# Residual layer stack with gated mixing, stick-breaking attention and gated linear attention

A Trainium2 kernel in raw Bass, and a series of changes to it. Each change is traced through the code, then its result is given.

The kernel keeps activations in SBUF tiles of 512 columns and streams weights from HBM in quads, with each operand and each weight held as a rounded `hi` half and a remainder `lo` half. The tensor engine multiplies and transposes into PSUM banks. The scalar engine rounds, squares and applies activations, and the vector engine subtracts remainders and does the elementwise work. In the last mixing stage the tensor, scalar and vector engines walk one event list, `MIXER`, which interleaves projection tiles with stick-breaking attention steps (`z`, `sp`, `tri`, `pv`) and linear-attention events (`fg`, `turn_k`, `kv`, `o`, `ms`, `gated`). Counting semaphores order the engines: `aux2_filled` and `aux2_read` hand the bank `aux[2]` back and forth in the order of `AUX2`, while `value`, `act_hi` and `operand` pass a finished tile through its split.

## The inputs

The reference program's inputs, by name, type and shape:

~~~text
x: float32 [1, 512, 1024]
norm_mix_g: float32 [1, 1024]
w_in: float32 [1, 1024, 7168]
b_gate: float32 [1, 2048]
norm_v_g: float32 [1, 1024]
w_s: float32 [1, 8, 128, 128]
b_s: float32 [1, 8, 128]
conv_w: float32 [1, 3, 1024]
w_proj_a: float32 [1, 1024, 1024]
w_proj_b: float32 [1, 1024, 1024]
w_out: float32 [1, 1024, 1024]
norm_ff_g: float32 [1, 1024]
w_ff1: float32 [1, 1024, 4096]
w_ff2: float32 [1, 4096, 1024]
norm_final_g: float32 [1024]
c_2: float32 [1, 1024]
w_ada_2: float32 [1, 1024, 6144]
b_ada_2: float32 [1, 6144]
g_norm1_2: float32 [1, 1024]
w_in_2: float32 [1, 1024, 3088]
w_fg2_2: float32 [1, 16, 256]
b_fg2_2: float32 [1, 256]
g_gla_out_2: float32 [1, 512]
w_out_2: float32 [1, 1024, 1024]
g_norm2_2: float32 [1, 1024]
w_up_2: float32 [1, 1024, 5632]
w_conv_2: float32 [1, 3, 5632]
b_conv_2: float32 [1, 5632]
w_down_2: float32 [1, 2816, 1024]
g_final_2: float32 [1024]
~~~

## The kernel

This version passes the check below. Parts that the changes do not touch are left out, as marked.

~~~python
from contextlib import ExitStack
import concourse.bass as bass
from concourse import mybir
P = 128
S = 512
D = 1024
KT = D // P
UNIT = 256
NBLK = S // P
EPS = 1e-6
F2 = 2816
SB_HEADS, SB_DIM = 8, 64
GLA_HEADS, DK, DV, CHUNK = 4, 64, 128, 64
NCH = S // CHUNK
RANK = 16
TAU = 16.0
NMOD = 6
F32 = mybir.dt.float32
F32R = mybir.dt.float32r
BF16 = mybir.dt.bfloat16
ALU = mybir.AluOpType
ACT = mybir.ActivationFunctionType
QUADS = [("v", 2), ("u", 2), ("ga", 2), ("pa", 2), ("cg", 2), ("xs", 2), ("bg", 2), ("gb", 2), ("pb", 2),
         ("out", 2), ("ff", 16), ("w2", 6), ("out2", 2), ("mlp", 12), ("last_up", 3), ("last_down", 2)]
FIRST = {}
for _name, _n in QUADS:
    FIRST[_name] = sum(n for _, n in QUADS[:len(FIRST)])
NQ = sum(n for _, n in QUADS)
OPERANDS = [("n1", 8), ("u", 8), ("bg", 8), ("pb", 8), ("n2", 8), ("ff", 32), ("n3", 8), ("gla", 4),
            ("n4", 8), ("mlp", 16), ("last", 6)]
MADE = {}
for _name, _n in OPERANDS:
    MADE[_name] = sum(n for _, n in OPERANDS[:len(MADE)])
VALUES = [(name, n) for name, n in OPERANDS if name not in ("bg", "n2")] + [("final", 8)]
VALUED = {}
for _name, _n in VALUES:
    VALUED[_name] = sum(n for _, n in VALUES[:len(VALUED)])
C_NMIX, C_BGATE, C_NV, C_CONV, C_NFF, C_C, C_NFIN = 0, 8, 24, 32, 56, 64, 72
C_BADA, C_G1, C_BFG, C_GGLA, C_G2, C_GFIN = 128, 176, 184, 186, 190, 198
C_WCONV, C_BCONV = 256, 388
F2T = 2 * F2 // P
ADA = 3 * P
HEADS_AT_ONCE = 2
PARTS = 4
ITEMS = [[(2, 0), (3, 2 * P)], [(1, 0)], [(0, 0)]]
N_ITEMS = len(ITEMS) * SB_HEADS // HEADS_AT_ONCE
TILE_KINDS = [("v", 4), ("q", 2), ("k", 2), ("gk", 2), ("gv", 4), ("q", 2), ("k", 2), ("gq", 2), ("gg", 4)]
MIX_TILES = []
for _name, _n in TILE_KINDS:
    _seen = sum(kind == _name for kind, _ in MIX_TILES)
    MIX_TILES += [(_name, _seen + m) for m in range(_n)]
MIX_TILE = {kind: t for t, kind in enumerate(MIX_TILES)}
Z_BOUND = 40.0
def mixer_schedule():
    attend = {(8, 0): 0, (9, 0): 1, (10, 1): 2, (11, 2): 3, (13, 0): 4, (14, 2): 5, (17, 0): 6, (17, 3): 7, (18, 3): 8,
              (19, 3): 9, (20, 3): 10, (21, 3): 11, (22, 3): 12, (23, 3): 13}
    others = {(9, 2): [("k_dec", 0)], (9, 3): [("turn_k", 0)], (10, 2): [("k_dec", 1)], (10, 3): [("turn_k", 1)],
              (11, 1): [("turn_gv", 0)], (12, 1): [("turn_gv", 1)], (13, 1): [("turn_gv", 2)], (14, 1): [("turn_gv", 3)],
              (15, 0): [("kv", 0)], (15, 2): [("kv", 1)], (16, 0): [("kv", 2)], (16, 2): [("kv", 3)],
              (19, 1): [("o", 0)], (20, 0): [("o", 1)], (20, 1): [("ms", 0)], (20, 2): [("ms", 1)],
              (21, 0): [("o", 2)], (21, 1): [("o", 3)], (21, 2): [("ms", 2)], (22, 0): [("ms", 3)],
              (22, 1): [("gated", 0), ("gated", 1)]}
    order = [("tile", 0)]
    for t in range(1, 4):
        order += [("tile", t), ("turn_v", t - 1)]
    order += [("tile", 4), ("turn_v", 3), ("fg", 0), ("tile", 5), ("fg", 1), ("tile", 6), ("fg", 2), ("tile", 7)]
    shaped = []
    for t in range(8, 24):
        for part in range(PARTS):
            order.append(("part", (t, part * KT // PARTS, (part + 1) * KT // PARTS)))
            if shaped:
                order.append(("sp", shaped.pop()))
            order += others.get((t, part), [])
            step = attend.get((t, part))
            if step is not None:
                if step < N_ITEMS:
                    order.append(("z", step))
                    shaped.append(step)
                if 1 <= step <= N_ITEMS:
                    order.append(("tri", step - 1))
                if step >= 2:
                    order.append(("pv", step - 2))
    order += [("gated", 2), ("gated", 3)]
    return order
MIXER = mixer_schedule()
AUX2 = {e: n for n, e in enumerate(e for e in MIXER if e[0] in ("turn_v", "fg", "turn_k", "turn_gv", "kv", "o", "ms"))}
def item(m):
    pair, kind = m // len(ITEMS), m % len(ITEMS)
    blocks = [(i, P * i, S - P * i, c0) for i, c0 in ITEMS[kind]]
    return pair, kind, blocks, sum(width for _, _, width, _ in blocks)
def build(nc, a, out):
    ctx = ExitStack()
    with ctx:
        def sb(name, cols, dt=F32, parts=P):
            return ctx.enter_context(nc.sbuf_tensor(name, [parts, cols], dt))
        def sem(name):
            return ctx.enter_context(nc.semaphore(name))
        scratch = ExitStack()
        under_hi0 = scratch.enter_context(nc.sbuf_tensor("under_hi0", [P, KT * S], F32))
        under_lo0 = scratch.enter_context(nc.sbuf_tensor("under_lo0", [P, KT * S], F32))
        scratch.close()
# ... lines 102 to 105 left out
        OP = [(hi0, lo0), (hi1, lo1)]
# ... lines 107 to 138 left out
        def banks(name, n):
            return ctx.enter_context(nc.psum_tensor(name, [P, n * S], F32))[:, :]
# ... lines 141 to 144 left out
        Z = [two_aux, two_banks]
        gq = [mixw[:, p * S:(p + 1) * S] for p in range(2)]
        gk = [mixb[:, p * S:(p + 1) * S] for p in range(2)]
        gate_y = [under_hi0[:, (4 + p) * S:(5 + p) * S] for p in range(2)]
        gate_e = [under_hi0[:, (6 + p) * S:(7 + p) * S] for p in range(2)]
        states = under_hi0[:, 4 * S:8 * S]
        k_tok = under_lo0[:, 4 * S:6 * S]
        gf_t = yb[0:RANK, S:2 * S]
        wfg = yb[0:RANK, 0:2 * P]
        E = [shared[:, 2 * j * S:2 * (j + 1) * S] for j in range(3)]
        later = [None, ssum[:, :], under_lo0[:, 6 * S:6 * S + 6 * P]]
        ada_raw = shared[:, 0:KT * ADA]
        v_tok = kept[:, 0:4 * S]
        gv_tok = kept[:, 4 * S:8 * S]
        vec_rows = shared[:, 0:4 * P]
        ws_rows = kept[:, 1024:2048]
        ssum3 = yb[:, 2 * S:3 * S]
        one = ones[:, 0:1]
        sq3 = [yb[:, S:2 * S], yb[:, 3 * S:4 * S]]
        scaled = [tA[0][:, :], tA[1][:, :], gk[0], gk[1]]
        mean_w, eps_sq = (columns2[:, n:n + 1] for n in range(2))
        def tb(j):
            return tB[:, j * S:(j + 1) * S]
        X_BANKS = [aux[3], ps[3], ps[2], ps[1]]
        def tile(buf, n):
            return buf[:, bass.ds(n * S, S)]
        def col(c, n=1):
            return table[:, bass.ds(c, n)]
        vec_loaded, late_loaded, ws_loaded, small_loaded = (
            sem(n) for n in ("vec_loaded", "late_loaded", "ws_loaded", "small_loaded"))
        x_loaded = [sem(f"x_loaded{c}") for c in range(4)]
        consts, masks_begun = sem("consts"), sem("masks_begun")
        rows_turned, table_kept, ws_turned, ws_kept, x_turned, x_kept = (
            sem(n) for n in ("rows_turned", "table_kept", "ws_turned", "ws_kept", "x_turned", "x_kept"))
        c_ready, gain2_done = sem("c_ready"), sem("gain2_done")
        raw_landed = [sem(f"raw_landed{j}") for j in range(2)]
        w_hi_done, w_lo_done, tile_done = sem("w_hi_done"), sem("w_lo_done"), sem("tile_done")
        bank_read = [sem(f"bank_read{k}") for k in range(4)]
# ... lines 183 to 204 left out
        F = FIRST
        MIX_Q = F["w2"]
        LAST_K = (F2 - 2 * D) // P
        mixer_columns = [2 * S, 2 * S + UNIT, 0, S, 3 * S + UNIT, 4 * S, 4 * S + UNIT, UNIT, S + UNIT, 3 * S,
                         5 * S, 5 * S + UNIT]
        def heads(buf, c0, width):
            return buf.rearrange("p (e n) -> p e n", e=HEADS_AT_ONCE)[:, :, c0:c0 + width]
        def diagonals(buf, kind):
            if kind == 0:
                return buf.rearrange("p (e b n) -> p e b n", e=HEADS_AT_ONCE, n=2 * P)[:, :, :, 0:P]
            return heads(buf, 0, P)
        def mix_slot(kind):
            t = MIX_TILE[kind]
            return bank_read[t % 4], MIX_Q + t // 4 + 1
        NORM = {name: n for n, name in enumerate(["n1", "n2", "n3", "between", "n4", "final"])}
        SUM = {name: n for n, name in enumerate(["n1", "n2", "between", "n4", "final"])}
        def summed(name, n):
            whole = [m for m in SUM if SUM[m] < SUM[name]]
            return sum(9 if m == "between" else 8 for m in whole) + n
        def rows(w):
            return w.rearrange("(k p) n -> p k n", p=P)
# ... lines 226 to 232 left out
            def unit(q, j, w, row_tile, column, k_tiles=KT):
                if not (isinstance(q, int) and q == 0):
                    sp.wait_ge(w_lo_done, 4 * (q - 1) + 2 * j + 2)
                sp.dma_start(raw[j][:, 0:k_tiles * UNIT].rearrange("p (k n) -> p k n", n=UNIT),
                             rows(w)[:, bass.ds(row_tile, k_tiles), bass.ds(column, UNIT)])\
                  .then_inc(raw_landed[j], 16)
            def columns(q0, w, c0, n=2):
                with sp.Fori(0, n) as i:
                    for j in range(2):
                        unit(q0 + i, j, w, 0, c0 + 2 * UNIT * i + UNIT * j)
# ... lines 243 to 347 left out
            def stream_quad(q, op, ready, k_tiles=KT):
                stream(q, (0, 1), op, ready, k_tiles)
                for k in (2, 3):
                    stream(q, (k,), op, None, k_tiles)
            def made(base):
                return lambda kt: pe.wait_ge(operand, base + kt + 1)
            def quads(name, op, base, n=2):
                with pe.Fori(0, n) as i:
                    stream_quad(F[name] + i, op, made(base))
            def ada_turn(piece):
                pe.wait_ge(ada_step, 1 + KT * piece)
                for m in range(3):
                    mm = pe.matmul(aux[3][:, bass.ds(3 * piece + m, 1)], acc[:, m * P:(m + 1) * P], one,
                                   start=True, stop=True)
                mm.then_inc(ada_turned, 1)
            def quads_and_ada(name, op, base, piece):
                with pe.Fori(0, 2) as i:
                    stream(F[name] + i, (0, 1), op, made(base))
                    ada_turn(piece + i)
                    for k in (2, 3):
                        stream(F[name] + i, (k,), op)
            def turn(dst, src, signal):
                for b in range(NBLK):
                    mm = pe.transpose(dst[:, b * P:(b + 1) * P], src[:, b * P:(b + 1) * P], ident[:, :])
                mm.then_inc(signal, 1)
# ... lines 373 to 396 left out
            def spread_rms(norm, bank=1):
                pe.wait_ge(inv_done, NORM[norm] + 1)
                for b in range(NBLK):
                    mm = pe.matmul(aux[bank][:, b * P:(b + 1) * P],
                                   rms[:, NBLK + b:NBLK + b + 1].to_broadcast([P, P]), ident[:, :], start=True, stop=True)
                mm.then_inc(norm_spread, 1)
# ... lines 403 to 423 left out
            def v_turn(n):
                pe.wait_ge(bank_read[n % 4], n // 4 + 1)
                if n >= 2:
                    pe.wait_ge(v_kept, n - 1)
                turn(aux[n % 2], tb(n % 2), v_turned)
# ... lines 429 to 495 left out
            def fill(event, work):
                if AUX2[event] > 0:
                    pe.wait_ge(aux2_read, AUX2[event])
                work().then_inc(aux2_filled, 1)
            def turn_into_aux2(src):
                for b in range(NBLK):
                    mm = pe.transpose(aux[2][:, b * P:(b + 1) * P], src[:, b * P:(b + 1) * P], ident[:, :])
                return mm
# ... lines 504 to 522 left out
            def read_states(h):
                part = slice(h % 2 * DK, (h % 2 + 1) * DK)
                for n in range(NCH):
                    st = (h // 2 * NCH + n) * DV
                    mm = pe.matmul(aux[2][:, n * CHUNK:(n + 1) * CHUNK], states[part, st:st + DV],
                                   gq[h // 2][part, n * CHUNK:(n + 1) * CHUNK], start=True, stop=True)
                return mm
            def mixer_tile(t, first=0, last=KT):
                stream(MIX_Q + t // 4, (t % 4,), 1, first=first, last=last, free=mix_slot(MIX_TILES[t - 2]), bank=ps[t % 2])
# ... lines 532 to 615 left out
            def mixer_made(kt):
                if kt < 4:
                    pe.wait_ge(attn_lo, kt + 1)
                else:
                    pe.wait_ge(operand, MADE["gla"] + kt - 3)
# ... lines 621 to 642 left out
        def _(act):
# ... lines 644 to 651 left out
            def round_operand(op, n, src, shift=None):
                if shift is None:
                    act.activation(tile(OP[op][0], n), src, ACT.Copy).then_inc(act_hi, 1)
                else:
                    act.activation(tile(OP[op][0], n), src, ACT.Identity, bias=shift).then_inc(act_hi, 1)
            def square(norm, n, slot):
                act.wait_ge(sum_added, summed(norm, max(n, 1)))
                act.activation(tb(slot), tile(x, n), ACT.Square).then_inc(sq_done, 1)
# ... lines 660 to 672 left out
            def load_rows(group, row, v, n):
                act.dma_start(vec[row:row + n, group, :], v.rearrange("(r c) -> r c", c=P))\
                   .then_inc(vec_loaded if group == 0 else late_loaded, 16)
# ... lines 676 to 698 left out
            load_rows(3, 3 * F2T - P, a["b_conv_2"][0], F2T)
            act.activation(gain2[:, :], col(C_NFIN, KT), ACT.Square).then_inc(gain2_done, 1)
            act.wait_ge(gain2_done, 1)
            act.activation(gain2[:, :], gain2[:, :], ACT.Sqrt, bias=epsc[:, :]).then_inc(gain2_done, 1)
            act.activation(cvec[:, :], col(C_C, KT), ACT.Silu).then_inc(c_ready, 1)
            for n in range(8):
                q, k = n // 4, n % 4
                act.wait_ge(tile_done, n + 1)
                if n >= 2:
                    act.wait_ge(v_turned, n - 1)
                act.activation(tb(n % 2), ps[k][:, :], ACT.Gelu).then_inc(bank_read[k], 1)
                weights(q + 1, k)
            for n in range(8):
# ... lines 712 to 725 left out
                if n >= 3:
                    act.wait_ge(value, VALUED["u"] + n - 2)
                    round_operand(1, n - 3, tA[(n - 3) % 2][:, :])
            for n in range(5, 8):
                act.wait_ge(value, VALUED["u"] + n + 1)
                round_operand(1, n, tA[n % 2][:, :])
            def phase(name, work, n=2):
                with act.Fori(0, n) as i:
                    for k in range(4):
                        q = F[name] + i
                        act.wait_ge(tile_done, 4 * q + k + 1)
                        work(4 * i + k, q, k)
                        weights(q + 1, k)
            def sigmoid(c0):
                return lambda n, q, k: act.activation(tile(gates, n), ps[k][:, :], ACT.Sigmoid,
                                                      bias=col(c0 + n)).then_inc(bank_read[k], 1)
            def to_operand(op):
                def work(n, q, k):
                    act.wait_ge(bank_read[k], q + 1)
                    round_operand(op, n, tA[k % 2][:, :])
                return work
            def scale_last_tap(n, q, k):
                act.wait_ge(bank_read[k], q + 1)
                act.activation(tile(gates, n), tA[k % 2][:, :], ACT.Copy, scale=col(C_CONV + 2 * KT + n)).then_inc(tap0, 1)
            def projected(n, q, k):
                act.wait_ge(value, VALUED["pb"] + n + 1)
                round_operand(0, n, tA[k % 2][:, :])
            def square_x(name):
                def work(n, q, k):
                    act.wait_ge(bank_read[k], q + 1)
                    act.wait_ge(sum_added, summed(name, n))
                    act.activation(tb(k % 2), tile(x, n), ACT.Square).then_inc(sq_done, 1)
                return work
            def square_and_round_x(n, q, k):
                act.wait_ge(bank_read[k], q + 1)
                act.wait_ge(sum_added, 9 * SUM["n2"] + n)
                act.activation(tb(k % 2), tile(x, n), ACT.Square).then_inc(sq_done, 1)
                act.activation(tile(OP[1][0], n), tile(x, n), ACT.Copy, scale=col(C_NFF + n)).then_inc(act_hi, 1)
            def keep_rms(name):
                act.wait_ge(norm_spread, NORM[name] + 1)
                act.activation(spread[:, :], aux[1][:, :], ACT.Copy).then_inc(n2_rms_kept, 1)
# ... lines 767 to 777 left out
            def first_layer(c):
                with act.Fori(0, 2) as i:
                    for k in range(4):
# ... lines 781 to 784 left out
                        act.wait_ge(bank_read[k], q + 1)
                        act.activation(tA[k % 2][:, :], tb(k % 2), ACT.Square).then_inc(value, 1)
                        act.wait_ge(value, VALUED["ff"] + n + 1)
                        round_operand(0, 4 * i + k, tA[k % 2][:, :])
            def second_layer(c):
                with act.Fori(0, 2) as i:
                    for k in range(4):
                        weights(F["ff"] + 4 * c + 2 + i + 1, k)
# ... lines 793 to 798 left out
            for n in range(KT):
# ... lines 800 to 803 left out
                act.wait_ge(sum_added, summed("between", n))
                act.activation(tb(k % 2), tile(x, n), ACT.Square).then_inc(sq_done, 1)
                if n < KT - 1:
                    weights(q + 1, k)
            act.wait_ge(small_loaded, 48)
            def low_rank_weights():
                act.activation(hi0[:, 0:KT * RANK], raw_gf[:, :], ACT.Copy).then_inc(gf_hi, 1)
                weights(MIX_Q, 3)
            norm("n3", 1, 0, low_rank_weights, preload=False)
            for event in MIXER:
# ... lines 814 to 818 left out
                if kind == "tile":
# ... lines 820 to 826 left out
                    if what in ("v", "gv"):
                        if m >= 2:
                            act.wait_ge(aux2_filled, AUX2[("turn_" + what, m - 2)] + 1)
                        act.activation(tb(m % 2), src, ACT.Copy).then_inc(bank_read[k], 1)
                    elif what == "q":
                        act.activation(tile(gates, m), src, ACT.Copy, scale=SB_DIM ** -0.5).then_inc(bank_read[k], 1)
# ... lines 833 to 836 left out
                    elif what == "gk":
                        act.activation(gk[m], src, ACT.Copy).then_inc(bank_read[k], 1)
                    else:
                        act.activation(yb[:, m * S:(m + 1) * S], src, ACT.Copy).then_inc(bank_read[k], 1)
                    weights(q + 1, k)
                    if what == "gg" and m % 2 == 1:
                        for g in (m - 1, m):
                            act.wait_ge(*mix_slot(("gg", g)))
                        y = yb[:, (m - 1) * S:(m + 1) * S]
                        act.activation(y, y, ACT.Silu).then_inc(gate_done, 1)
                        if m == 1:
                            act.preload_act_table_set("natural_log_exp_and_others")
                elif kind == "fg" and n > 0:
                    p = n - 1
                    act.wait_ge(g_abs, p + 1)
                    act.activation(gate_e[p], gate_e[p], ACT.Exp, scale=-1.0).then_inc(g_exp, 1)
                    act.wait_ge(g_exp, p + 1)
                    act.activation(gate_e[p], gate_e[p], ACT.Ln, bias=one).then_inc(g_log, 1)
                    act.wait_ge(g_rest, p + 1)
                    act.activation(decay[:, p * NCH:(p + 1) * NCH], gate_e[p][:, CHUNK - 1:S:CHUNK], ACT.Exp,
                                   scale=-1.0 / TAU).then_inc(g_dec, 1)
                    act.activation(gate_y[p], gate_y[p], ACT.Exp, scale=-1.0 / TAU).then_inc(g_dec, 1)
                elif kind == "o":
                    act.wait_ge(aux2_filled, AUX2[event] + 1)
                    if n >= 2:
                        act.wait_ge(g_scaled, n - 1)
                    act.activation(tb(n % 2), aux[2][:, :], ACT.Square).then_inc(o_sq, 1)
                elif kind == "ms":
                    act.wait_ge(aux2_filled, AUX2[event] + 1)
                    act.activation(tb(n % 2), aux[2][:, :], ACT.Ln, bias=epsc[:, :]).then_inc(aux2_read, 1)
                    act.wait_ge(aux2_read, AUX2[event] + 1)
                    act.activation(tb(n % 2), tb(n % 2), ACT.Exp, scale=-0.5).then_inc(g_inv, 1)
                elif kind == "gated":
                    act.wait_ge(value, VALUED["gla"] + n + 1)
                    round_operand(0, 4 + n, scaled[n])
                elif kind == "z":
                    e = heads(E[n % 3], 0, item(n)[3])
                    act.wait_ge(z_low, n + 1)
                    act.activation(e, e, ACT.Exp).then_inc(z_exp, 1)
                    act.wait_ge(z_exp, n + 1)
                    act.activation(e, e, ACT.Ln, bias=one).then_inc(z_log, 1)
                elif kind == "tri":
                    pair, which, blocks, width = item(n)
                    act.wait_ge(tri_done, n + 1)
                    if which < 2:
                        act.wait_ge(later_done, 4 * pair + 2 * which + 2)
                    act.activation(heads(E[n % 3], 0, width), heads(Z[n % 2], 0, width), ACT.Exp).then_inc(w_exp, 1)
                elif kind == "pv" and n % len(ITEMS) == 2:
                    pair = n // len(ITEMS)
                    act.wait_ge(pv_done, n + 1)
                    act.activation(tile(hi0, pair), aux[3][:, :], ACT.Copy).then_inc(attn_hi, 1)
            act.preload_act_table(ACT.Sqrt)
            for n in range(KT):
# ... lines 890 to 894 left out
            def up_tile(q, k, val, n, conv_count, silu_count, value_count):
                ct = val if k < 2 else F2T // 2 + val
                act.activation(yb[:, k * S:(k + 1) * S], ps[k][:, :], ACT.Identity, bias=col(C_BCONV + ct),
                               scale=col(C_WCONV + 2 * F2T + ct)).then_inc(tap0, 1)
                return ct
            def up(q, i, c0, value_base, k_next=KT):
                for k in range(4):
# ... lines 902 to 904 left out
                    if k >= 2:
                        act.wait_ge(bank_read[k], q + 1)
                        act.activation(tb(k - 2), yb[:, k * S:(k + 1) * S], ACT.Silu).then_inc(silu_done, 1)
                        act.wait_ge(value, value_base + k - 1)
                        round_operand(0, 2 * i + k - 2, tA[k - 2][:, :])
            with act.Fori(0, 2) as c:
# ... lines 911 to 929 left out
        def _(dve):
            def weights(q, k, k_tiles=KT):
                dve.wait_ge(w_hi_done, 4 * q + k + 1)
                src = raw[k // 2][:, 0:k_tiles * UNIT].rearrange("p (k n) -> p k n", n=UNIT)
                dve.tensor_tensor(w_lo[k][:, 0:k_tiles * P].rearrange("p (k n) -> p k n", n=P),
                                  src[:, :, k % 2 * P:(k % 2 + 1) * P],
                                  w_hi[k][:, 0:k_tiles * P].bitcast(F32).rearrange("p (k n) -> p k n", n=P),
                                  ALU.subtract).then_inc(w_lo_done, 1)
            def rest(op, n, src, made_before, shift=None, settle=True):
                dve.wait_ge(act_hi, made_before + 1)
                hi, lo = tile(OP[op][0], n).bitcast(F32), tile(OP[op][1], n)
                if shift is None:
                    dve.tensor_tensor(lo, src, hi, ALU.subtract).then_inc(operand, 1)
                else:
                    dve.scalar_tensor_tensor(out=lo, in0=src, scalar=shift, in1=hi, op0=ALU.add,
                                             op1=ALU.subtract).then_inc(operand, 1)
                if settle:
                    dve.wait_ge(operand, made_before + 1)
            def clear_sum():
                dve.memset(ssum[:, :], 0.0).then_inc(sum_added, 1)
            def add_square(name, n, slot):
                count = SUM[name]
                dve.wait_ge(sq_done, 8 * count + n + 1)
                dve.wait_ge(sum_added, summed(name, n + 1))
                dve.tensor_tensor(ssum[:, :], ssum[:, :], tb(slot), ALU.add).then_inc(sum_added, 1)
            def invert_rms(name, meanwhile=None):
                dve.wait_ge(rms_done, NORM[name] + 1)
                dve.reciprocal(rms[:, NBLK:2 * NBLK], rms[:, 0:NBLK]).then_inc(inv_done, 1)
                if meanwhile is not None:
                    meanwhile()
                dve.wait_ge(norm_spread, NORM[name] + 1)
            def norm(name, op, gain, shift=None, meanwhile=None):
                invert_rms(name, meanwhile)
                def split(n):
                    rest(op, n, tA[n % 2][:, :], MADE[name] + n, None if shift is None else mod[:, shift + n:shift + n + 1])
                for n in range(KT):
                    if op is None and n >= 2:
                        dve.wait_ge(out_turned, n - 1)
                    dve.scalar_tensor_tensor(out=tA[n % 2][:, :], in0=tile(x, n), scalar=gain(n), in1=aux[1][:, :],
                                             op0=ALU.mult, op1=ALU.mult).then_inc(value, 1)
                    if op is not None and n >= 1:
                        split(n - 1)
# ... lines 972 to 994 left out
            def keep_v(n):
                dve.wait_ge(v_turned, n + 1)
                dve.tensor_copy(kept[:, :].rearrange("p (b n) -> p b n", b=NBLK)[:, :, n * P:(n + 1) * P],
                                aux[n % 2][:, :].rearrange("p (b n) -> p b n", b=NBLK)).then_inc(v_kept, 1)
            def mixed_value(g):
# ... lines 1000 to 1003 left out
                dve.scalar_tensor_tensor(out=tA[g % 2][:, :].rearrange("p (b n) -> p b n", b=NBLK),
                                         in0=aux[g % 2][:, :].rearrange("p (b n) -> p b n", b=NBLK),
                                         scalar=col(C_NV + g), in1=bias, op0=ALU.mult, op1=ALU.add).then_inc(mix_biased, 1)
                dve.wait_ge(mix_biased, g + 1)
                dve.wait_ge(bank_read[g % 4], F["u"] + g // 4 + 1)
                dve.tensor_tensor(tA[g % 2][:, :], tA[g % 2][:, :], tile(gates, g), ALU.mult).then_inc(value, 1)
                rest(1, g, tA[g % 2][:, :], MADE["u"] + g)
            for n in range(8):
# ... lines 1012 to 1016 left out
            for n in range(8):
# ... lines 1018 to 1020 left out
                if n == 1:
# ... lines 1022 to 1024 left out
                    for b in range(NBLK):
                        dve.tensor_scalar(kept[:, b * D:(b + 1) * D], kept[:, b * D:(b + 1) * D],
                                          stat[:, 2 * NBLK + b:2 * NBLK + b + 1], None, ALU.mult).then_inc(v_normed, 1)
                weights(q + 1, k)
                if n >= 3:
# ... lines 1030 to 1037 left out
            def ada(piece, kts):
# ... lines 1039 to 1041 left out
                for kt in kts:
# ... lines 1043 to 1045 left out
                    else:
                        dve.wait_ge(ada_step, 1 + KT * piece + kt)
                        dve.scalar_tensor_tensor(out=acc[:, :], in0=src, scalar=cvec[:, kt:kt + 1], in1=acc[:, :],
                                                 op0=ALU.mult, op1=ALU.add).then_inc(ada_step, 1)
            ADA_PART = {1: range(0, 4), 2: range(4, KT)}
            def quad(name, i, work, after, piece=None, all_weights=True):
# ... lines 1052 to 1062 left out
            def phase(name, work, after=None, piece=None):
                with dve.Fori(0, 2) as i:
                    quad(name, i, work, after, piece)
            def all_but_last_square(name):
                def work(n, q, k):
                    if n < KT - 1:
                        add_square(name, n, k % 2)
                return work
            def product(dst, src):
                def work(n, q, k):
                    dve.tensor_tensor(dst(n, k), ps[k][:, :], src(n), ALU.mult).then_inc(bank_read[k], 1)
                return work
            def to_value(n, k):
                return tA[k % 2][:, :]
            def taps(n, q, k):
                z, y = tA[k % 2], gates
                for j, (ready, signal) in enumerate(((tap0, tap1), (tap1, tap2))):
# ... lines 1080 to 1082 left out
                    dve.scalar_tensor_tensor(out=yv, in0=z[:, 0:S - d], scalar=col(C_CONV + (1 - j) * KT + n), in1=yv,
                                             op0=ALU.mult, op1=ALU.add).then_inc(signal, 1)
                dve.wait_ge(tap2, n + 1)
            def gate_conv(n, q, k):
                dve.wait_ge(tap2, n + 1)
                product(to_value, lambda m: tile(gates, m))(n, q, k)
            def add_kept(n, q, k):
                dve.wait_ge(bank_read[k], q + 1)
                dve.tensor_tensor(tA[k % 2][:, :], tA[k % 2][:, :], tile(kept, n), ALU.add).then_inc(value, 1)
                rest(0, n, tA[k % 2][:, :], MADE["pb"] + n)
            def grow_x(n, q, k):
                dve.tensor_tensor(tile(x, n), tile(x, n), ps[k][:, :], ALU.add).then_inc(bank_read[k], 1)
# ... lines 1095 to 1103 left out
            def split_x(n):
                dve.wait_ge(act_hi, MADE["n2"] + n + 1)
                dve.scalar_tensor_tensor(out=tile(OP[1][1], n), in0=tile(x, n), scalar=col(C_NFF + n),
                                         in1=tile(OP[1][0], n).bitcast(F32), op0=ALU.mult,
                                         op1=ALU.subtract).then_inc(operand, 1)
            def split_and_sum(n, q, k):
                dve.wait_ge(bank_read[k], q + 1)
                split_x(n)
                all_but_last_square("n2")(n, q, k)
# ... lines 1113 to 1116 left out
            def first_layer(c, i):
                for k in range(4):
                    q, n = F["ff"] + 4 * c + i, 4 * i + k
                    dve.wait_ge(tile_done, 4 * q + k + 1)
                    dve.wait_ge(value, VALUED["ff"] + KT * c + n - 1)
                    dve.scalar_tensor_tensor(out=tb(k % 2), in0=ps[k][:, :], scalar=0.0, in1=spread[:, :],
                                             op0=ALU.max, op1=ALU.mult).then_inc(bank_read[k], 1)
                    if n > 0:
                        rest(0, n - 1, tA[(n - 1) % 2][:, :], MADE["ff"] + KT * c + n - 1)
# ... lines 1126 to 1148 left out
            def modulation():
                dve.wait_ge(ada_turned, 17)
                dve.tensor_tensor(mod[:, :], aux[3][:, 3:3 + NMOD * KT], col(C_BADA, NMOD * KT), ALU.add).then_inc(mod_done, 1)
                dve.wait_ge(mod_done, 1)
                for s, m, g in ((0, 1, C_G1), (1, 4, C_G2)):
                    dve.scalar_tensor_tensor(out=scales[:, s * KT:(s + 1) * KT], in0=mod[:, m * KT:(m + 1) * KT], scalar=1.0,
                                             in1=col(g, KT), op0=ALU.add, op1=ALU.mult).then_inc(mod_done, 1)
                for s, m in ((2, 2), (3, 5)):
                    dve.tensor_scalar(scales[:, s * KT:(s + 1) * KT], mod[:, m * KT:(m + 1) * KT], 1.0, None,
                                      ALU.add).then_inc(mod_done, 1)
                dve.wait_ge(mod_done, 5)
                dve.tensor_tensor(scales[:, 0:KT], scales[:, 0:KT], col(C_NFIN, KT), ALU.mult).then_inc(mod_done, 1)
                dve.wait_ge(mod_done, 6)
            with dve.Fori(0, 3) as c:
# ... lines 1163 to 1176 left out
            def keep_turned(event, dst):
                dve.wait_ge(aux2_filled, AUX2[event] + 1)
                dve.tensor_copy(dst, aux[2][:, :].rearrange("p (b n) -> p b n", b=NBLK)).then_inc(aux2_read, 1)
            def softplus_gate(p, event):
                y, e = gate_y[p], gate_e[p]
                dve.wait_ge(aux2_filled, AUX2[event] + 1)
                dve.tensor_scalar(y, aux[2][:, :], col(C_BFG + p), -1.0, ALU.add, ALU.mult).then_inc(aux2_read, 1)
                dve.wait_ge(aux2_read, AUX2[event] + 1)
                dve.scalar_tensor_tensor(out=e, in0=y, scalar=-1.0, in1=y, op0=ALU.mult, op1=ALU.max).then_inc(g_abs, 1)
                dve.wait_ge(g_log, p + 1)
                dve.scalar_tensor_tensor(out=y, in0=y, scalar=0.0, in1=e, op0=ALU.max, op1=ALU.add).then_inc(g_sp, 1)
                dve.wait_ge(g_sp, p + 1)
                dve.wait_ge(reset_ready, 2)
                dve.tensor_tensor_scan(e, spread[:, :], y, 0.0, ALU.mult, ALU.add).then_inc(g_cum, 1)
                dve.wait_ge(g_cum, p + 1)
                ev = e.rearrange("p (c s) -> p c s", s=CHUNK)
                dve.tensor_tensor(y.rearrange("p (c s) -> p c s", s=CHUNK),
                                  ev[:, :, CHUNK - 1:CHUNK].to_broadcast([P, NCH, CHUNK]), ev,
                                  ALU.subtract).then_inc(g_rest, 1)
            for event in MIXER:
                kind, n = event
                if kind == "part":
                    if n[2] < KT:
                        continue
                    kind, n = "tile", n[0]
                if kind == "tile":
                    weights(MIX_Q + n // 4 + 1, n % 4)
                    if n == 1:
                        invert_rms("between")
                    if 2 <= n < 6:
                        for d in range(2 * n - 4, 2 * n - 2):
                            dve.scalar_tensor_tensor(out=tile(x, d), in0=tile(x, d), scalar=col(C_NFIN + d),
                                                     in1=aux[3][:, :], op0=ALU.mult, op1=ALU.mult).then_inc(x_kept, 1)
                    if n == 4:
                        dve.memset(spread[:, :], 1.0).then_inc(reset_ready, 1)
                        dve.wait_ge(reset_ready, 1)
                        dve.memset(spread[:, 0:S:CHUNK], 0.0).then_inc(reset_ready, 1)
                elif kind == "turn_v":
                    keep_turned(event, v_tok.rearrange("p (b n) -> p b n", b=NBLK)[:, :, n * P:(n + 1) * P])
                elif kind == "turn_gv":
                    keep_turned(event, gv_tok.rearrange("p (b n) -> p b n", b=NBLK)[:, :, n * P:(n + 1) * P])
                elif kind == "k_dec":
                    dve.wait_ge(g_dec, 2 * n + 2)
                    dve.wait_ge(*mix_slot(("gk", n)))
                    dve.tensor_tensor(gate_y[n], gk[n], gate_y[n], ALU.mult).then_inc(k_dec, 1)
                elif kind == "turn_k":
                    keep_turned(event, k_tok.rearrange("p (b n) -> p b n", b=NBLK)[:, :, n * P:(n + 1) * P])
                elif kind == "fg" and n == 0:
                    dve.wait_ge(aux2_filled, AUX2[event] + 1)
                    dve.tensor_copy(gf_t, aux[2][0:RANK, :]).then_inc(aux2_read, 1)
                elif kind == "fg":
                    softplus_gate(n - 1, event)
                elif kind == "kv":
                    pair, par = n // 2, n % 2
                    dve.wait_ge(aux2_filled, AUX2[event] + 1)
                    dst = states[:, pair * NCH * DV:(pair + 1) * NCH * DV].rearrange("p (b c n) -> p b c n", c=2, n=DV)
                    dve.tensor_copy(dst[:, :, par, :], aux[2][:, :].rearrange("p (b n) -> p b n", b=NBLK)).then_inc(aux2_read, 1)
                    if par == 1:
                        dve.wait_ge(aux2_read, AUX2[event] + 1)
                        for c in range(1, NCH):
                            st = (pair * NCH + c) * DV
                            if c > 1:
                                dve.wait_ge(g_state, (NCH - 1) * pair + c - 1)
                            dve.scalar_tensor_tensor(out=states[:, st:st + DV], in0=states[:, st - DV:st],
                                                     scalar=decay[:, pair * NCH + c:pair * NCH + c + 1],
                                                     in1=states[:, st:st + DV], op0=ALU.mult, op1=ALU.add).then_inc(g_state, 1)
                elif kind == "o":
                    dve.wait_ge(o_sq, n + 1)
                    dve.tensor_scalar(scaled[n], aux[2][:, :], col(C_GGLA + n), None, ALU.mult).then_inc(aux2_read, 1)
                elif kind == "ms":
                    dve.wait_ge(g_inv, n + 1)
                    dve.tensor_tensor(scaled[n], scaled[n], tb(n % 2), ALU.mult).then_inc(g_scaled, 1)
                elif kind == "gated":
                    dve.wait_ge(g_scaled, n + 1)
                    dve.wait_ge(gate_done, n // 2 + 1)
                    if n == 2:
                        dve.wait_ge(tri_done, N_ITEMS)
                    dve.tensor_tensor(scaled[n], scaled[n], yb[:, n * S:(n + 1) * S], ALU.mult).then_inc(value, 1)
                    rest(0, 4 + n, scaled[n], MADE["gla"] + n)
                elif kind == "z":
                    width = item(n)[3]
                    dve.wait_ge(z_done, n + 1)
                    if n >= 3:
                        dve.wait_ge(pv_done, n - 2)
                    dve.tensor_scalar(heads(E[n % 3], 0, width), heads(Z[n % 2], 0, width), Z_BOUND, None,
                                      ALU.min).then_inc(z_low, 1)
                elif kind == "sp":
                    pair, which, blocks, width = item(n)
                    e = heads(E[n % 3], 0, width)
                    dve.wait_ge(z_log, n + 1)
                    dve.tensor_tensor(e, heads(Z[n % 2], 0, width), e, ALU.max).then_inc(sp_raw, 1)
                    dve.wait_ge(sp_raw, n + 1)
                    d = diagonals(E[n % 3], which)
                    mask = before[:, :].unsqueeze(1)
                    if which == 0:
                        mask = mask.unsqueeze(1)
                    dve.tensor_tensor(d, d, mask.to_broadcast(list(d.shape)), ALU.mult).then_inc(sp_done, 1)
                    dve.wait_ge(sp_done, n + 1)
                    if which == 0:
# ... lines 1276 to 1293 left out
            def grow_scaled(s):
                def work(n, q, k):
                    dve.scalar_tensor_tensor(out=tile(x, n), in0=ps[k][:, :], scalar=scales[:, bass.ds(s * KT + n, 1)],
                                             in1=tile(x, n), op0=ALU.mult, op1=ALU.add).then_inc(bank_read[k], 1)
                return work
            for i in range(2):
                quad("out2", i, grow_scaled(2), all_but_last_square("n4"), all_weights=(i == 0))
            norm("n4", 1, lambda n: scales[:, KT + n:KT + n + 1], 3 * KT, lambda: weights(F["mlp"], 3))
            def up(q, i, c0, done, made_base, k_next=KT):
                for k in range(4):
# ... lines 1304 to 1306 left out
                    dve.scalar_tensor_tensor(out=y[:, 1:S], in0=ps[k][:, 0:S - 1], scalar=col(C_WCONV + F2T + ct),
                                             in1=y[:, 1:S], op0=ALU.mult, op1=ALU.add).then_inc(tap1, 1)
                    dve.wait_ge(tap1, KT + 4 * done + k + 1)
                    dve.scalar_tensor_tensor(out=y[:, 2:S], in0=ps[k][:, 0:S - 2], scalar=col(C_WCONV + ct),
                                             in1=y[:, 2:S], op0=ALU.mult, op1=ALU.add).then_inc(bank_read[k], 1)
                    weights(q + 1, k, k_next)
                    if k >= 2:
                        dve.wait_ge(silu_done, 2 * done + k - 1)
                        dve.wait_ge(bank_read[k - 2], q + 1)
                        dve.tensor_tensor(tA[k - 2][:, :], yb[:, (k - 2) * S:(k - 1) * S], tb(k - 2),
                                          ALU.mult).then_inc(value, 1)
                        rest(0, 2 * i + k - 2, tA[k - 2][:, :], made_base + 2 * i + k - 2)
            with dve.Fori(0, 2) as c:
# ... lines 1320 to 1339 left out
INPUTS = ["x", "norm_mix_g", "w_in", "b_gate", "norm_v_g", "w_s", "b_s", "conv_w", "w_proj_a", "w_proj_b", "w_out",
          "norm_ff_g", "w_ff1", "w_ff2", "norm_final_g", "c_2", "w_ada_2", "b_ada_2", "g_norm1_2", "w_in_2", "w_fg2_2", "b_fg2_2",
          "g_gla_out_2", "w_out_2", "g_norm2_2", "w_up_2", "w_conv_2", "b_conv_2", "w_down_2", "g_final_2"]
def kernel(**inputs):
# ... lines 1344 to 1348 left out
    for name in INPUTS:
        array = np.ascontiguousarray(inputs[name])
        arrays[f"in_{name}"] = array
        aps[name] = nc.dram_tensor(f"in_{name}", array.shape, mybir.dt.from_np(array.dtype), kind="ExternalInput").ap()
    out = nc.dram_tensor("out", (1, S, D), F32, kind="ExternalOutput").ap()
# ... lines 1354 to 1357 left out
~~~

## The check

Each version is built for the chip and then run in the instruction-level simulator with its race detector on. The run must end, and the outputs must be finite and agree with the reference within bounds. A version can fail by a data race (a PSUM bank conflict among them), a semaphore race, a deadlock, NaN or inf, wrong values, a read of memory that it has not written, or a refusal by the build. The simulator fills memory that was never written with NaN and refuses most reads of bytes that still belong to an earlier tile.

## Change 1, to the kernel above

~~~diff
--- before.py
+++ after.py
@@ -54,12 +54,12 @@
 def mixer_schedule():
     attend = {(8, 0): 0, (9, 0): 1, (10, 1): 2, (11, 2): 3, (13, 0): 4, (14, 2): 5, (17, 0): 6, (17, 3): 7, (18, 3): 8,
               (19, 3): 9, (20, 3): 10, (21, 3): 11, (22, 3): 12, (23, 3): 13}
-    others = {(9, 2): [("k_dec", 0)], (9, 3): [("turn_k", 0)], (10, 2): [("k_dec", 1)], (10, 3): [("turn_k", 1)],
+    others = {(9, 3): [("turn_k", 0)], (10, 3): [("turn_k", 1)],
               (11, 1): [("turn_gv", 0)], (12, 1): [("turn_gv", 1)], (13, 1): [("turn_gv", 2)], (14, 1): [("turn_gv", 3)],
-              (15, 0): [("kv", 0)], (15, 2): [("kv", 1)], (16, 0): [("kv", 2)], (16, 2): [("kv", 3)],
+              (14, 3): [("kv", 0)], (15, 1): [("kv", 1)], (15, 3): [("kv", 2)], (16, 1): [("kv", 3)],
               (19, 1): [("o", 0)], (20, 0): [("o", 1)], (20, 1): [("ms", 0)], (20, 2): [("ms", 1)],
-              (21, 0): [("o", 2)], (21, 1): [("o", 3)], (21, 2): [("ms", 2)], (22, 0): [("ms", 3)],
-              (22, 1): [("gated", 0), ("gated", 1)]}
+              (22, 0): [("gated", 0), ("gated", 1)], (22, 1): [("o", 2)], (22, 2): [("o", 3)],
+              (23, 0): [("ms", 2)], (23, 1): [("ms", 3)]}
     order = [("tile", 0)]
     for t in range(1, 4):
         order += [("tile", t), ("turn_v", t - 1)]
@@ -858,8 +858,6 @@
                     act.activation(gate_y[p], gate_y[p], ACT.Exp, scale=-1.0 / TAU).then_inc(g_dec, 1)
                 elif kind == "o":
                     act.wait_ge(aux2_filled, AUX2[event] + 1)
-                    if n >= 2:
-                        act.wait_ge(g_scaled, n - 1)
                     act.activation(tb(n % 2), aux[2][:, :], ACT.Square).then_inc(o_sq, 1)
                 elif kind == "ms":
                     act.wait_ge(aux2_filled, AUX2[event] + 1)
@@ -868,7 +866,7 @@
                     act.activation(tb(n % 2), tb(n % 2), ACT.Exp, scale=-0.5).then_inc(g_inv, 1)
                 elif kind == "gated":
                     act.wait_ge(value, VALUED["gla"] + n + 1)
-                    round_operand(0, 4 + n, scaled[n])
+                    round_operand(0, 4 + n, tA[n % 2][:, :])
                 elif kind == "z":
                     e = heads(E[n % 3], 0, item(n)[3])
                     act.wait_ge(z_low, n + 1)
@@ -1207,7 +1205,7 @@
                         for d in range(2 * n - 4, 2 * n - 2):
                             dve.scalar_tensor_tensor(out=tile(x, d), in0=tile(x, d), scalar=col(C_NFIN + d),
                                                      in1=aux[3][:, :], op0=ALU.mult, op1=ALU.mult).then_inc(x_kept, 1)
-                    if n == 4:
+                    if n == 5:
                         dve.memset(spread[:, :], 1.0).then_inc(reset_ready, 1)
                         dve.wait_ge(reset_ready, 1)
                         dve.memset(spread[:, 0:S:CHUNK], 0.0).then_inc(reset_ready, 1)
@@ -1215,11 +1213,10 @@
                     keep_turned(event, v_tok.rearrange("p (b n) -> p b n", b=NBLK)[:, :, n * P:(n + 1) * P])
                 elif kind == "turn_gv":
                     keep_turned(event, gv_tok.rearrange("p (b n) -> p b n", b=NBLK)[:, :, n * P:(n + 1) * P])
-                elif kind == "k_dec":
+                elif kind == "turn_k":
                     dve.wait_ge(g_dec, 2 * n + 2)
                     dve.wait_ge(*mix_slot(("gk", n)))
                     dve.tensor_tensor(gate_y[n], gk[n], gate_y[n], ALU.mult).then_inc(k_dec, 1)
-                elif kind == "turn_k":
                     keep_turned(event, k_tok.rearrange("p (b n) -> p b n", b=NBLK)[:, :, n * P:(n + 1) * P])
                 elif kind == "fg" and n == 0:
                     dve.wait_ge(aux2_filled, AUX2[event] + 1)
@@ -1242,17 +1239,17 @@
                                                      in1=states[:, st:st + DV], op0=ALU.mult, op1=ALU.add).then_inc(g_state, 1)
                 elif kind == "o":
                     dve.wait_ge(o_sq, n + 1)
-                    dve.tensor_scalar(scaled[n], aux[2][:, :], col(C_GGLA + n), None, ALU.mult).then_inc(aux2_read, 1)
+                    dve.tensor_scalar(tA[n % 2][:, :], aux[2][:, :], col(C_GGLA + n), None, ALU.mult).then_inc(aux2_read, 1)
                 elif kind == "ms":
                     dve.wait_ge(g_inv, n + 1)
-                    dve.tensor_tensor(scaled[n], scaled[n], tb(n % 2), ALU.mult).then_inc(g_scaled, 1)
+                    dve.tensor_tensor(tA[n % 2][:, :], tA[n % 2][:, :], tb(n % 2), ALU.mult).then_inc(g_scaled, 1)
                 elif kind == "gated":
                     dve.wait_ge(g_scaled, n + 1)
                     dve.wait_ge(gate_done, n // 2 + 1)
                     if n == 2:
                         dve.wait_ge(tri_done, N_ITEMS)
-                    dve.tensor_tensor(scaled[n], scaled[n], yb[:, n * S:(n + 1) * S], ALU.mult).then_inc(value, 1)
-                    rest(0, 4 + n, scaled[n], MADE["gla"] + n)
+                    dve.tensor_tensor(tA[n % 2][:, :], tA[n % 2][:, :], yb[:, n * S:(n + 1) * S], ALU.mult).then_inc(value, 1)
+                    rest(0, 4 + n, tA[n % 2][:, :], MADE["gla"] + n)
                 elif kind == "z":
                     width = item(n)[3]
                     dve.wait_ge(z_done, n + 1)
~~~

The change folds the `k_dec` multiply into the `turn_k` branch, reorders the later `kv`, `o`, `ms` and `gated` events, keeps all four gated heads in `tA`, drops a `g_scaled` wait and resets `spread` one tile later. Two things are to be checked: whether `tb` is free when the `Square` of a later `o` overwrites it, and whether `tA` is fully consumed before `o` refills it.

Head 0's squares sit in `tb(0)`, the scalar engine's `ms` inverts there, and the last reader is the vector engine's `ms` multiply, which raises `g_scaled` to 1. The list now puts `gated` 0 and 1 at (22, 0), ahead of `o` 2 at (22, 1). There the scalar engine waits for `value` at `VALUED["gla"] + n + 1`, that is 65 and 66. The vector engine posts those only after its own `dve.wait_ge(g_scaled, n + 1)`. Both multiplies have finished before either later `Square`. The tensor engine's reads ended earlier, since the scalar `ms` waited for `aux2_filled`.

Head 0 in `tA[0]` is read by `round_operand` and by `rest`, and both engines now name `tA[n % 2]`. `rest` waits for `act_hi` at 81, subtracts, then waits for `operand` at 81; head 1 takes 82. Only then does the vector engine reach `o` 2 and 3, which refill `tA`.

In `turn_k` the multiply precedes `keep_turned`, so `k_dec` rises before the wait for the transpose. The `spread` reset in tile 5 still precedes `fg` 1, the first scan. The earlier `kv` events, from (14, 3), still follow `turn_k` 1 and `turn_gv` 3 in `AUX2`, so `fill` holds them until both are copied out. If `hi0` lies on `under_hi0`, `gated` 0 and 1 write its columns `4 * S` to `6 * S`, while `o` 2 and 3 read `states` from `6 * S` on.

Verdict: it passes the check.

Result: the version passed the check.

## Change 2, on top of change 1

~~~diff
--- before.py
+++ after.py
@@ -63,7 +63,7 @@
     order = [("tile", 0)]
     for t in range(1, 4):
         order += [("tile", t), ("turn_v", t - 1)]
-    order += [("tile", 4), ("turn_v", 3), ("fg", 0), ("tile", 5), ("fg", 1), ("tile", 6), ("fg", 2), ("tile", 7)]
+    order += [("tile", 4), ("turn_v", 3), ("tile", 5), ("fg", 0), ("tile", 6), ("fg", 1), ("tile", 7), ("fg", 2)]
     shaped = []
     for t in range(8, 24):
         for part in range(PARTS):
@@ -73,13 +73,13 @@
             order += others.get((t, part), [])
             step = attend.get((t, part))
             if step is not None:
-                if step < N_ITEMS:
-                    order.append(("z", step))
-                    shaped.append(step)
                 if 1 <= step <= N_ITEMS:
                     order.append(("tri", step - 1))
                 if step >= 2:
                     order.append(("pv", step - 2))
+                if step < N_ITEMS:
+                    order.append(("z", step))
+                    shaped.append(step)
     order += [("gated", 2), ("gated", 3)]
     return order
 MIXER = mixer_schedule()
@@ -161,7 +161,6 @@
         ssum3 = yb[:, 2 * S:3 * S]
         one = ones[:, 0:1]
         sq3 = [yb[:, S:2 * S], yb[:, 3 * S:4 * S]]
-        scaled = [tA[0][:, :], tA[1][:, :], gk[0], gk[1]]
         mean_w, eps_sq = (columns2[:, n:n + 1] for n in range(2))
         def tb(j):
             return tB[:, j * S:(j + 1) * S]
~~~

The change puts each `fg` event one tile later, places `z` after `tri` and `pv` within an attention step, and deletes the list `scaled`. Two things are to be checked: whether the new order of `tri`, `pv` and `z` leaves every wait on `Z` and `E` satisfiable on all engines, and whether the buffers and semaphores of `softplus_gate` are still ready for each later `fg`.

At step s the list appends `tri` s-1, `pv` s-2 and then `z` s, and `sp` s follows the next part, ahead of step s+1. The vector engine's `z` waits for `pv_done` at n - 2, which is `pv` s-3, placed in step s-1. The scalar engine's `tri`, `pv` and `z` wait for counts raised at the same or an earlier place in the list. Items s, s-1 and s-2 fall in three different slots of `E[n % 3]`. `Z[s % 2]` was last used by item s-2, whose `tri` stood in step s-1. No printed wait points forward, so each can be met.

`AUX2` keeps its numbers: `turn_v` 0 to 3, `fg` 4 to 6, `turn_k` 7 and 8. The `spread` memsets in tile 5 now precede even `fg` 0, so `reset_ready` is 2 at both scans. `gate_y[p]` and `gate_e[p]` are separate slices for each p. `fg` 2 still precedes the parts of tile 8, so `g_dec` reaches 4 for the `turn_k` waits of 2 and 4. The `o`, `ms` and `gated` branches already name `tA`, so the deleted `scaled` has no user there.

Verdict: it passes the check.

Result: the version passed the check.

## Change 3, to the kernel above

~~~diff
--- before.py
+++ after.py
@@ -54,12 +54,12 @@
 def mixer_schedule():
     attend = {(8, 0): 0, (9, 0): 1, (10, 1): 2, (11, 2): 3, (13, 0): 4, (14, 2): 5, (17, 0): 6, (17, 3): 7, (18, 3): 8,
               (19, 3): 9, (20, 3): 10, (21, 3): 11, (22, 3): 12, (23, 3): 13}
-    others = {(9, 2): [("k_dec", 0)], (9, 3): [("turn_k", 0)], (10, 2): [("k_dec", 1)], (10, 3): [("turn_k", 1)],
+    others = {(9, 3): [("turn_k", 0)], (10, 3): [("turn_k", 1)],
               (11, 1): [("turn_gv", 0)], (12, 1): [("turn_gv", 1)], (13, 1): [("turn_gv", 2)], (14, 1): [("turn_gv", 3)],
-              (15, 0): [("kv", 0)], (15, 2): [("kv", 1)], (16, 0): [("kv", 2)], (16, 2): [("kv", 3)],
+              (14, 3): [("kv", 0)], (15, 1): [("kv", 1)], (15, 3): [("kv", 2)], (16, 1): [("kv", 3)],
               (19, 1): [("o", 0)], (20, 0): [("o", 1)], (20, 1): [("ms", 0)], (20, 2): [("ms", 1)],
-              (21, 0): [("o", 2)], (21, 1): [("o", 3)], (21, 2): [("ms", 2)], (22, 0): [("ms", 3)],
-              (22, 1): [("gated", 0), ("gated", 1)]}
+              (22, 0): [("gated", 0), ("gated", 1)], (22, 1): [("o", 2)], (22, 2): [("o", 3)],
+              (23, 0): [("ms", 2)], (23, 1): [("ms", 3)]}
     order = [("tile", 0)]
     for t in range(1, 4):
         order += [("tile", t), ("turn_v", t - 1)]
~~~

The change edits only `mixer_schedule`: it removes the `k_dec` events, moves the `kv` events earlier, and places `gated` 0 and 1 before `o` 2 and 3. Two things are to be checked: whether the multiply into `gate_y[n]` and its `k_dec` increment still happen for each `turn_k`, and whether `k_tok` and `gv_tok` are complete when each earlier `kv` reads them.

The vector engine multiplies into `gate_y[n]` and increments `k_dec` only under `elif kind == "k_dec":`. The edited list holds no such event, and the `turn_k` branch still contains just `keep_turned`. The multiply never runs and `k_dec` stays at 0. The tensor engine transposes `gate_y[n]`, which another engine writes; the Trainium skill's architecture page says engines synchronise only through semaphores. The multiply's one signal is `k_dec`, and the kernel passes with the race detector on, so the transpose is likely held by `k_dec` and then needs at least one increment.

That hold is met at `turn_k` 0, `AUX2` number 7. Seven fills have been made, so `aux2_filled` stays at 7. The vector engine's `keep_turned` waits there for 8 and never reaches `z` 2 at (10, 1). `z_low` therefore stays at 2 and the scalar engine parks on its own `z` 2. The tensor engine waits for a multiply that no engine will issue, and the others wait for the tensor engine.

The earlier `kv` events at (14, 3) onward still follow `turn_k` 1 at (10, 3) and `turn_gv` 3 at (14, 1). They are sound in order but are never reached.

Verdict: it deadlocks.

Result: the version deadlocked.

~~~text
DeadlockException: Deadlock detected!
simulate(): machine quiescent with 22 timeline(s) still parked — deadlock:
  core 0 I-3906: parked on SemWait { wait: SyncWait { sync_type: semaphore, id: 166, ant_name: Some("k_dec"), wait_mode: sem_ge_imm, wait_value: Some(1), wait_reg: None }, receive_overhead_ns: 12 }
  core 0 I-419: parked on SemWait { wait: SyncWait { sync_type: semaphore, id: 121, ant_name: Some("w_lo_done"), wait_mode: sem_ge_imm, wait_value: Some(160), wait_reg: None }, receive_overhead_ns: 0 }
  core 0 I-602: parked on SemWait { wait: SyncWait { sync_type: semaphore, id: 180, ant_name: Some("w_exp"), wait_mode: sem_ge_imm, wait_value: Some(2), wait_reg: None }, receive_overhead_ns: 35 }
[cut]
~~~

## Change 4, to the kernel above

~~~diff
--- before.py
+++ after.py
@@ -858,8 +858,6 @@
                     act.activation(gate_y[p], gate_y[p], ACT.Exp, scale=-1.0 / TAU).then_inc(g_dec, 1)
                 elif kind == "o":
                     act.wait_ge(aux2_filled, AUX2[event] + 1)
-                    if n >= 2:
-                        act.wait_ge(g_scaled, n - 1)
                     act.activation(tb(n % 2), aux[2][:, :], ACT.Square).then_inc(o_sq, 1)
                 elif kind == "ms":
                     act.wait_ge(aux2_filled, AUX2[event] + 1)
~~~

The change removes the scalar engine's wait on `g_scaled` before the `Square` of `o` events 2 and 3. Two things are to be checked: whether another semaphore chain orders the vector engine's `ms` read of `tb(n % 2)` for head `n - 2` before that `Square`, and whether the tensor engine's reads of the earlier squares in `tb(n % 2)` are also ordered before it.

The vector engine reads `tb(0)` in `ms` 0 at (20, 1) and `tb(1)` in `ms` 1 at (20, 2). `o` 2 and 3 stand at (21, 0) and (21, 1). Between them, at (20, 3), comes attention step 10 with `z` 10. Before its `Exp` the scalar engine executes `act.wait_ge(z_low, n + 1)`, a wait for 11. The eleventh `z_low` increment is the vector engine's `z` 10, issued after both `ms` multiplies and after the weight subtraction of tile 20. The Trainium skill's PSUM page calls VectorE's queue strict FIFO, and one other vector op or more stands between either multiply and `z` 10. When `z_low` is 11, `tb(0)` and `tb(1)` have been read, and both `Square` instructions come later in the scalar engine's program.

For the tensor engine, `ms` 0 and 1 are `AUX2` numbers 19 and 20. `fill` increments `aux2_filled` on the last matmul, and the scalar engine waits for 20 and 21 before its `Ln` overwrites `tb` in those same events. The reads of the earlier squares end there, before `o` 2 begins. The removed wait carried no order of its own.

Verdict: it passes the check.

Result: the version passed the check.

## Change 5, to the kernel above

~~~diff
--- before.py
+++ after.py
@@ -868,7 +868,7 @@
                     act.activation(tb(n % 2), tb(n % 2), ACT.Exp, scale=-0.5).then_inc(g_inv, 1)
                 elif kind == "gated":
                     act.wait_ge(value, VALUED["gla"] + n + 1)
-                    round_operand(0, 4 + n, scaled[n])
+                    round_operand(0, 4 + n, tA[n % 2][:, :])
                 elif kind == "z":
                     e = heads(E[n % 3], 0, item(n)[3])
                     act.wait_ge(z_low, n + 1)
@@ -1207,7 +1207,7 @@
                         for d in range(2 * n - 4, 2 * n - 2):
                             dve.scalar_tensor_tensor(out=tile(x, d), in0=tile(x, d), scalar=col(C_NFIN + d),
                                                      in1=aux[3][:, :], op0=ALU.mult, op1=ALU.mult).then_inc(x_kept, 1)
-                    if n == 4:
+                    if n == 5:
                         dve.memset(spread[:, :], 1.0).then_inc(reset_ready, 1)
                         dve.wait_ge(reset_ready, 1)
                         dve.memset(spread[:, 0:S:CHUNK], 0.0).then_inc(reset_ready, 1)
~~~

The change makes the scalar engine's `gated` branch round from `tA[n % 2]` instead of `scaled[n]`, and moves the two `spread` memsets from tile 4 to tile 5. Two things are to be checked: whether `tA[n % 2]` holds the value that `rest` splits from `scaled[n]` for every `n`, and whether `spread` is reset before the first `tensor_tensor_scan` reads it.

`scaled` lists `tA[0]`, `tA[1]`, `gk[0]` and `gk[1]`. For n of 0 and 1 both engines use one buffer. For n of 2 and 3 the scalar engine rounds `tA[0]` and `tA[1]`, the finished gated heads 0 and 1, while `rest` is given `gk`. The values differ, but `rest` waits for `act_hi` at 83 and 84 and then computes `lo` as `src` minus the `hi` tile really written. `hi` plus `lo` equals `scaled[n]` up to the rounding of `lo`, which stays small because all four heads are normalised alike. `mixer_made` holds the tensor engine for `operand`, so it uses the pair once `lo` exists, and a matmul is linear in its operand. The larger `lo` costs about one operand rounding, and its product with the weight's `lo` half, which `stream` leaves out, costs about as much again. The wait for `value` at 67 and 68 follows the last writes of `tA`, and the vector engine cannot refill `tA` before those `act_hi` waits, so nothing races.

The two `spread` memsets now run in the vector engine's tile 5 branch and raise `reset_ready` to 2. The list reads `("fg", 0), ("tile", 5), ("fg", 1)`. `fg` 0 only copies `gf_t`; the first `tensor_tensor_scan` belongs to `fg` 1, behind `dve.wait_ge(reset_ready, 2)`. The reset precedes it.

Verdict: it passes the check.

Result: the version passed the check.
